# A change to a kernel

A Trainium2 kernel in raw Bass. Each change is traced through the code before it is run; then its result is given, and at the end why.

## The inputs

From the reference program:

~~~python
D_MODEL = 1024
BATCH = 1
SEQ = 256
DEPTH = 2
N_A_LAYERS = DEPTH // 2
N_B_LAYERS = DEPTH - N_A_LAYERS
CONV_WIDTH = 3
D_FF = 2816
N_HEADS = 8
QK_NOPE_DIM = 128
QK_ROPE_DIM = 64
V_HEAD_DIM = 128
Q_LORA_RANK = 512
KV_LORA_RANK = 256
ROPE_THETA = 10000.0
RMS_EPS = 1e-6
Q_BLOCK = 128
DEPTH_2 = 1
GRID_W = 64
CTX_LEN = 256
N_MIXERS = 3
EPS = 1e-6
D_FF_2 = 4 * D_MODEL
N_DIRS = 2
GLA_HEADS = 4
GLA_DK = D_MODEL // 2
GLA_DV = D_MODEL
GLA_HK = GLA_DK // GLA_HEADS
GLA_HV = GLA_DV // GLA_HEADS
GLA_IN = 2 * GLA_DK + 2 * GLA_DV
GLA_GATE_RANK = 16
GLA_TAU = 16.0
GLA_CHUNK = 64
MLSTM_HEADS = 4
MLSTM_INNER = 2 * D_MODEL
MLSTM_HD = MLSTM_INNER // MLSTM_HEADS
MLSTM_QKV_BLOCK = 4
MLSTM_N_BLOCKS = MLSTM_INNER // MLSTM_QKV_BLOCK
MLSTM_CONV = 4
MLSTM_CHUNK = 64
POOL_WINDOWS = (2, 4, 8, 16)
POOL_GROUP = D_MODEL // len(POOL_WINDOWS)
_drawn_inputs = setup_inputs
def setup_inputs(seed=0):
    out = dict(first_inputs(seed))
    for name, value in second_inputs(seed + 1).items():
        if name != "x":
            out[name + "_2"] = value
    return out
def setup_inputs(seed=0):
    import zlib
    import numpy as np
    out = dict(_drawn_inputs(seed))
    spreads = {}
    factors = {'b_mix_norm': 8.0,
     'b_q_norm': 8.0,
     'kv_in_norm': 8.0,
     'kv_norm': 8.0,
     'ffn_norm': 3.268,
     'final_norm': 2.715,
     'ada_b_2': 3.254,
     'norm1_g_2': 6.989,
     'norm2_g_2': 19.681,
     'gla_b_a_2': 6.241,
     'gla_g_head_2': 8.0,
     'final_g_2': 7.732}
    for name, (base, spread) in spreads.items():
        noise = np.random.default_rng([zlib.crc32(name.encode()), seed]).standard_normal(out[name].shape)
        drawn = base * np.exp(spread * noise) if base else spread * noise
        out[name] = jnp.asarray(drawn.astype(out[name].dtype))
    for name, factor in factors.items():
        out[name] = (out[name] * factor).astype(out[name].dtype)
    return out
~~~

## The kernel

This version passes the check below. Parts that the changes do not touch are left out, as marked.

~~~python
from contextlib import ExitStack, contextmanager
import numpy as np
import concourse.bass as bass
from concourse import mybir
F32 = mybir.dt.float32
F32R = mybir.dt.float32r
ALU = mybir.AluOpType
ACT = mybir.ActivationFunctionType
AX = mybir.AxisListType
P = 128
T = 256
D = 1024
DC = D // P
FF = 2816
FC = FF // P
HEADS = 8
HP = HEADS // 2
# ... lines 18 to 23 left out
QK_SCALE = (128 + 64) ** -0.5
GLA_SCALE = 128 ** -0.5
INV_TAU = 1.0 / 16.0
RING = 4
LEAD = 3
BLK = 8
LATE = 4
SIDE = 4
OUT_PARTS = ((0, 4), (4, 6), (6, 8))
# ... lines 33 to 51 stand in the diff
    late = iter([*range(2 * DC, 3 * DC), *range(4 * DC, 5 * DC)])
    for u, n in ((8, 1), (12, 1), (16, 1), (20, 1), (29, 1), (33, 1), (34, 1), (35, 1), (36, 1), (37, 1), (38, 2), (39, 2),
                 (40, 2)):
        after[PHASE_AT["ctx_gate"] + u] = [next(late) for _ in range(n)]
    for j in range(8):
        after[PHASE_AT["mlp_up"] + LEAD + 4 * j + 3] = [5 * DC + j]
# ... lines 58 to 64 left out
POS = [p for p, (kind, _) in enumerate(ORDER) if kind == "w"]
SIDE_TILES = [*range(DC, 2 * DC), *range(3 * DC, 4 * DC)]
# ... lines 67 to 72 stand in the diff
                  ("b_gate", 8), ("b_ada", 48), ("conv_mix", 3 * DC),
                  ("conv0", 3 * 2 * FC), ("conv1", 3 * 2 * FC)]:
    VEC[_name] = sum(n for _, n in VEC.values()), _n
NVEC = sum(n for _, n in VEC.values())
CST = {}
for _name, _n in [("ones", P), ("eps", P), ("ident", P), ("mask_f", 4 * P), ("mask_b", 2 * P),
                  ("sums_f", 3 * P), ("sums_b", 3 * P), ("halves", 4), ("all_but_bias", 1)]:
# ... lines 80 to 86 stand in the diff
    def __init__(self, eng):
# ... lines 88 to 101 left out
    def sig(self, ins, sem, by=1):
        self.n[sem.name] = self.n.get(sem.name, 0) + by
        ins.then_inc(sem, by)
# ... lines 105 to 108 left out
    def loop(self, times, per):
# ... lines 110 to 113 left out
        for name in {*self.n, *self.per}:
            k = self.n.get(name, 0) - self.start.get(name, 0)
            assert k == self.per.get(name, 0), (name, k, self.per.get(name, 0))
            self.n[name] = self.start.get(name, 0) + k * times
        self.i, self.per = None, {}
def at(t, k):
    return t[:, k * T:(k + 1) * T] if isinstance(k, int) else t[:, bass.ds(k * T, T)]
def ctx_chunks(beside, m):
    return [k for k in range(DC) if max(k - 1, 0) == m] if beside else []
def program(nc, stream, xT, ctxT, vec, cst, rot, wa2, crow, out):
    ctx = ExitStack()
    def sb(name, cols, dt=F32, stack=ctx, rows=P):
        return stack.enter_context(nc.sbuf_tensor(name, [rows, cols], dt))
    with ctx:
# ... lines 128 to 133 left out
        wa2s = sb("wa2s", D, rows=GATE_ROWS)
        wa2r = sb("wa2r", D, F32R, rows=GATE_ROWS)
        t1 = sb("t1", T, F32R, rows=GATE_ROWS)
# ... lines 137 to 148 left out
        xhi = sb("xhi", DC * T, F32R, stage)
        xlo = sb("xlo", DC * T, F32R, stage)
# ... lines 151 to 156 left out
        yhi = sb("yhi", FC * T, F32R, stage)
        ylo = sb("ylo", FC * T, F32R, stage)
# ... lines 159 to 176 left out
        qr = sb("qr", HP * T, F32, stage)
        kn = sb("kn", HEADS * T, F32, stage)
        kr = sb("kr", 2 * T, F32, stage)
# ... lines 180 to 195 left out
        rt = sb("rt", 4 * T, F32, stage)
# ... lines 197 to 236 left out
        ps = [ctx.enter_context(nc.psum_tensor(f"ps{i}", [P, 512], F32)) for i in range(8)]
# ... lines 238 to 241 left out
        def ev(name):
            if name not in named:
                named[name] = ctx.enter_context(nc.semaphore(name))
            return named[name]
# ... lines 246 to 250 left out
        pe_units = ev("pe_units")
        tile_read = ev("tile_read")
        xhi_ready = ev("xhi_ready")
        x_ready = ev("x_ready")
# ... lines 255 to 274 left out
        def rot_of(name):
            return rt_tab[:, ROT[name][0]:ROT[name][0] + ROT[name][1]]
# ... lines 277 to 281 left out
        def _(sp):
# ... lines 283 to 288 left out
            half = DC * T // 2
            sp.dma_start(vt[:, :], vec).then_inc(ev("gains"), 16)
            sp.dma_start(h[:, 0:half], xT[:, 0:half]).then_inc(ev("x_loaded0"), 16)
            load(0)
            sp.dma_start(h[:, half:], xT[:, half:]).then_inc(ev("x_loaded1"), 16)
# ... lines 294 to 308 left out
            sp.dma_start(rt_tab[:, :], rot).then_inc(ev("tables_late"), 16)
# ... lines 310 to 320 left out
            for name in ("down0", "down1"):
                first = POS[PHASE_AT[name]] // RING * RING
                with sp.Fori(0, (first - done) // RING) as g:
                    load_group(g * RING + done, g * RING + done - RING)
                done = -(-POS[PHASE_AT[name] + 3 * DC] // RING) * RING
# ... lines 326 to 330 left out
            for n, (first, last) in enumerate(OUT_PARTS):
                sp.wait_ge(ev("out_chunk"), n + 1)
                sp.dma_start(out[:, first * T:last * T], h[:, first * T:last * T]).then_inc(ev("stored"), 16)
# ... lines 334 to 339 stand in the diff
                pool.memset(unused, 0.0).then_inc(ev("zeros"), 1)
        @block.tensor
        def _(pe):
# ... lines 343 to 345 left out
            def tile_free(n, lag):
                if c.i is not None:
                    pe.wait_ge(tile_read, c.i * tiles_per[0] + (n - lag + 1))
                elif n - lag + 1 > 0:
                    pe.wait_ge(tile_read, n - lag + 1)
            def slot_of_next_unit():
# ... lines 352 to 354 left out
                if per and u >= PHASE_AT["mlp_down"]:
# ... lines 356 to 359 left out
            def units(n, K, hi, lo, sizes=(BLK,), lag=RING, chunks=None, then=None, after=0, final=None, both=None):
                blk, begin = 0, 0
                if chunks is not None and then is None:
                    pair = [slot_of_next_unit() for _ in range(2)]
                    for j in range(2):
                        tile_free(tile[0] + j, lag)
                    for k in range(K):
                        c.take(chunks)
                        for j, slot in enumerate(pair):
                            dst = ps[(tile[0] + j) % lag][:, 0:T]
                            w = slice(slot * D + k * P, slot * D + (k + 1) * P)
                            pe.matmul(dst, whi[:, w], at(hi, k), start=(k == 0), stop=False)
                            pe.matmul(dst, whi[:, w], at(lo, k), start=False, stop=False)
                            last = pe.matmul(dst, wlo[:, w], at(hi, k), start=False, stop=(k == K - 1))
                            if k == K - 1:
                                c.sig(last, pe_units)
                    blk, begin = 2 * K, 2
                for j in range(begin, n):
                    slot = slot_of_next_unit()
                    for b in range(sizes[j % len(sizes)]):
                        t, k = tile[0] + blk // K, blk % K
                        if k == 0:
                            tile_free(t, lag)
                        dst = ps[t % lag][:, 0:T]
                        w = slice(slot * D + b * P, slot * D + (b + 1) * P)
                        if chunks is not None and j == 0 and begin == 0:
                            c.take(chunks)
                        if final is not None and k >= K - LATE and (k == K - 1 or blk < K):
                            pe.wait_ge(y_ready, final - (K - 1 - k))
                        if both is None:
                            pe.matmul(dst, whi[:, w], at(hi, k), start=(k == 0), stop=False)
                            pe.matmul(dst, whi[:, w], at(lo, k), start=False, stop=False)
                        else:
                            halves = both[:, :].rearrange("p (s n) -> p s n", s=2)[:, :, k * T:(k + 1) * T]
                            pe.matmul(ps[t % lag][:, 0:2 * T], whi[:, w], halves, start=(k == 0), stop=False)
                        last = pe.matmul(dst, wlo[:, w], at(hi, k), start=False, stop=(k == K - 1))
                        blk += 1
                    c.sig(last, pe_units)
                    if then is not None and j == after:
                        then()
                tile[0] += blk // K
            def looped(times, n, K, hi, lo, sizes=(BLK,), lag=RING, final=None, both=None):
                t = tile[0]
                tiles_per[0] = sum(sizes[j % len(sizes)] for j in range(n)) // K
                with c.loop(times, {"unit": n, pe_units: n}):
                    units(n, K, hi, lo, sizes, lag, final=final, both=both)
                tile[0] = t + times * tiles_per[0]
            def moving(parts, hi, lo, between={}, n_tiles=4, banks=(0, 1, 2, 3)):
                for j, unit in enumerate(parts):
                    slot = slot_of_next_unit()
                    for half, (k, pair, first, final) in enumerate(unit):
                        w = slice(slot * D + half * 512, slot * D + (half + 1) * 512)
                        for tk in range(2):
                            t = tile[0] + 2 * pair + tk
                            dst = ps[banks[t % RING]][:, :]
                            tok = slice(k * T + tk * P, k * T + (tk + 1) * P)
# ... lines 416 to 420 left out
                    c.sig(last, pe_units)
# ... lines 422 to 426 left out
            def stat_of(pieces, width=T):
                c.n["root_ready"] = c.n.get("stat_ready", 0)
                c.again(root_ready)
                for k, piece in enumerate(pieces):
                    last = pe.matmul(STAT[:, 0:width], ones, piece, start=(k == 0), stop=(k == len(pieces) - 1))
                c.sig(last, stat_ready)
            def stat():
                c.take(ssum_ready, 8)
                stat_of([ssum[:, 0:T]])
            def column_stat_of(pieces):
                c.n["root_ready"] = c.n.get("stat_ready", 0)
                c.again(root_ready)
                for tk in range(2):
                    for k, piece in enumerate(pieces):
# ... lines 441 to 456 left out
            units(3 * DC, DC, xhi, xlo, chunks=x_ready, then=first_stat, after=1)
            units(DC, DC, yhi, ylo, chunks=y_ready)
            units(4, DC, xhi, xlo, chunks=x_ready, then=stat)
            looped(FC // 2 - 1, 4, DC, xhi, xlo)
# ... lines 461 to 477 stand in the diff
                slot = slot_of_next_unit()
# ... lines 479 to 486 stand in the diff
                        pe.matmul(dst, whi[:, w], at(chi, k), start=(k == 0), stop=False)
                        pe.matmul(dst, whi[:, w], at(clo, k), start=False, stop=False)
                        last = pe.matmul(dst, wlo[:, w], at(chi, k), start=False, stop=(k == RQ - 1))
# ... lines 490 to 500 stand in the diff
                    keys = (q + 1) * P
                    pe.matmul(o, qn[:, hd * T + q * P:hd * T + (q + 1) * P], kn[:, hd * T:hd * T + keys],
                              start=(q == 0), stop=False)
                    pe.matmul(o, qr[:, hd // 2 * T + q * P:hd // 2 * T + (q + 1) * P],
                              kr[:, hd % 2 * T:hd % 2 * T + keys], start=False, stop=False)
# ... lines 506 to 513 left out
                    last = pe.transpose(ps[5 + hd % 2][:, s * P:(s + 1) * P], sm[:, o:o + P], ident)
                last.then_inc(ev("turned"), 1)
# ... lines 516 to 521 stand in the diff
                pe.matmul(o[:, 0:T], vv[:, hd * P:(hd + 1) * P], pt[:, p0:p0 + T], start=True, stop=False)
                pe.matmul(o[:, P:T], vv[:, D + hd * P:D + (hd + 1) * P], pt[:, p0 + T:p0 + 3 * P], start=False, stop=True)\
                    .then_inc(ev("head_out"), 1)
            pair = []
            def out_chunk(k):
                if k == 0:
                    pair.extend(slot_of_next_unit() for _ in range(2))
                c.take(x_ready)
                for j, slot in enumerate(pair):
                    dst = ps[j][:, 0:T]
                    w = slice(slot * D + k * P, slot * D + (k + 1) * P)
                    pe.matmul(dst, whi[:, w], at(ohi, k), start=(k == 0), stop=False)
                    pe.matmul(dst, whi[:, w], at(olo, k), start=False, stop=False)
                    last = pe.matmul(dst, wlo[:, w], at(ohi, k), start=False, stop=(k == HEADS - 1))
# ... lines 536 to 555 stand in the diff
                    if hd + 2 < HEADS:
# ... lines 557 to 559 left out
            out_chunk(6)
            pe.wait_ge(ev("ctx_summed"), 2)
            stat_of([csq_c[:, 0:T], csq_c[:, T:2 * T]])
            out_chunk(7)
            tile[0] += 2
            units(DC - 2, DC, ohi, olo)
            units(4, DC, xhi, xlo, chunks=x_ready, then=stat)
            looped(FC // 2 - 1, 4, DC, xhi, xlo)
            c.take(y_ready, FC - LATE)
            c.n["y_ready"] += LATE
            looped(2, 12, FC, yhi, ylo, (8, 8, 6), final=c.n["y_ready"])
# ... lines 571 to 619 left out
            units(1, DC, zhi, zlo)
# ... lines 621 to 629 left out
            units(2, DC, xhi, xlo, chunks=x_ready)
            units(2, DC, xhi, xlo)
# ... lines 632 to 706 left out
            pe.wait_ge(ev("zeros"), 2)
# ... lines 708 to 747 left out
        def _(act):
# ... lines 749 to 751 left out
            def hi(n=1):
                for _ in range(n):
                    u = c.n.get("hi_ready", 0)
                    if u >= UNITS:
                        return
                    s = u % RING
                    pos, step = c.position(u, c.per.get("hi_ready", 0))
                    r = pos % RING
                    assert step % RING == 0
                    landed = 16 * (pos // RING + 1)
                    if step:
                        landed = c.i * (16 * step // RING) + landed
                    act.wait_ge(raw_ready[r], landed)
                    if u >= RING:
                        act.wait_ge(pe_units, c.value(hi_ready, 1 - RING))
                    c.sig(act.activation(whi[:, s * D:(s + 1) * D], raw[:, r * D:(r + 1) * D], ACT.Copy), hi_ready)
# ... lines 768 to 815 left out
            def resid(units_per, gain, gained=None, beside_ctx=False, ahead=0, last_square=None):
# ... lines 817 to 819 left out
                def four(i):
                    for m in range(4):
# ... lines 822 to 829 left out
                        if gain:
                            c.sig(act.activation(at(xhi, i * 4 + m), at(h, i * 4 + m), ACT.Copy,
# ... lines 832 to 848 left out
            def first_half(n):
                act.wait_ge(ev(f"x_loaded{n}"), 16)
                for k in range(4 * n, 4 * n + 4):
                    c.sig(act.activation(at(xhi, k), at(h, k), ACT.Copy, scale=col("g_mix0", k)), xhi_ready)
            def first_squares(n):
                half = slice(n * 4 * T, (n + 1) * 4 * T)
                act.activation(x_sq[:, half], h[:, half], ACT.Square).then_inc(ev("x_squares"), 1)
# ... lines 856 to 883 left out
            c.n["tile_read"] = 3 * DC
# ... lines 885 to 898 left out
            hi()
# ... lines 900 to 906 stand in the diff
            act.activation(khi[:, :], kf[:, :], ACT.Copy).then_inc(ev("khi_ready"), 1)
# ... lines 908 to 916 left out
            act.wait_ge(pe_units, PHASE_AT["uq"])
            for n in range(2):
                for tk in range(2):
# ... lines 920 to 930 stand in the diff
                act.wait_ge(ev("negmax"), hd + 1)
# ... lines 932 to 946 left out
            def ctx_square(b):
                half = slice(b * D, (b + 1) * D)
                act.activation(csq_c[:, half], c32[:, half], ACT.Square).then_inc(ev("ctx_squares"), 1)
            heads_out(0)
            act.wait_ge(ev("tables_late"), 32)
            act.activation(eye_r[:, :], ident, ACT.Copy).then_inc(ev("mask_parts"), 1)
            act.activation(mask_r[:, :], rot_of("mask_s"), ACT.Copy).then_inc(ev("mask_parts"), 1)
            hi()
            act.wait_ge(ev("ctx_loaded"), 16)
            ctx_square(0)
# ... lines 957 to 975 stand in the diff
                if hd == 5:
                    hi()
                if hd + 2 < HEADS:
                    exps(hd + 2)
                if hd in (1, 2):
                    head_hi(hd - 1)
                if hd == HEADS - 2:
                    act.activation(spare[:, 0:1], ones[:, 0:1], ACT.Sqrt)
            head_hi(HEADS - 1)
            sqrt_stat(D)
            c.n["tile_read"] += 8 + 4
# ... lines 987 to 998 left out
            tile = [sum(n for n in (3 * DC, DC, 2 * FC, DC, 4, 4, 8, 4, DC, 2 * FC, DC))]
            c.n["pe_units"] = PHASE_AT["ctx_gate"]
            def result(n_units, width=T):
                if n_units:
                    c.take(pe_units, n_units)
# ... lines 1004 to 1010 left out
            def gate_parts(n, d):
# ... lines 1012 to 1015 left out
                for b in range(2):
                    half = slice(b * 512, (b + 1) * 512)
                    act.activation(za[d][:, half], ps[5 + b][:, :], ACT.Abs).then_inc(ev("gate_abs"), 1)
                    last = act.activation(zm[d][:, half], ps[5 + b][:, :], ACT.Relu, scale=-1.0)
# ... lines 1020 to 1047 left out
            def queries(m):
# ... lines 1049 to 1051 left out
            def state_out(d):
                act.wait_ge(ev("state_out"), d + 1)
                for half in range(2):
                    last = act.activation(state[:, d * D + half * 512:d * D + (half + 1) * 512],
                                          ps[STATE_BANKS[d][half]][:, :], ACT.Copy)
# ... lines 1057 to 1191 left out
        def _(dve):
            c = Counts(dve)
            tile = [0]
            def lo(n=1):
                for _ in range(n):
                    u = c.n.get("unit", 0)
                    if u >= UNITS:
                        return
                    w = slice(u % RING * D, (u % RING + 1) * D)
                    pos = c.n.get("slots_done", 0)
                    assert ORDER[pos] == ("w", u)
                    r = slice(pos % RING * D, (pos % RING + 1) * D)
                    c.take(hi_ready)
                    c.sig(dve.tensor_tensor(wlo[:, w], raw[:, r], whi[:, w], ALU.subtract), slots_done)
                    c.n["unit"] = u + 1
            def link(ins):
                c.sig(ins, seq_dve)
                c.again(seq_dve)
# ... lines 1210 to 1287 left out
            def dot():
                ada_dot(ORDER[c.n["slots_done"]][1])
            def lo_and_dots(n):
                for _ in range(n):
                    lo()
                    while ORDER[c.n["slots_done"]][0] == "a":
                        dot()
# ... lines 1295 to 1330 left out
            def resid(units_per, gain, gate=None, gained=False, ada_from=None, ada_ctx=True, beside_ctx=False, ada_ms=(0, 1, 2, 3),
# ... lines 1332 to 1344 left out
                def four(i):
# ... lines 1346 to 1362 left out
                    for m in range(4):
# ... lines 1364 to 1372 left out
                        if gate is None:
                            ins = dve.tensor_tensor(hm, r, hm, ALU.add)
                        else:
                            ins = dve.scalar_tensor_tensor(out=hm, in0=r, scalar=mod[:, bass.ds(i * 4 + (gate + m), 1)],
# ... lines 1377 to 1412 left out
            for width, n in ((4 * T, 1), (2 * T, 2)):
                dve.tensor_tensor(x_sq[:, 0:width], x_sq[:, 0:width], x_sq[:, width:2 * width], ALU.add)\
# ... lines 1415 to 1420 left out
            for i in range(2):
# ... lines 1422 to 1425 left out
                for j in range(4):
# ... lines 1427 to 1440 left out
                    link(tap_zero(j, vt_col(w)))
# ... lines 1442 to 1453 left out
            def latent_lo(first, last):
                for k in range(first, last):
                    c.take(xhi_ready)
                    c.sig(dve.scalar_tensor_tensor(out=at(olo, k), in0=at(h, k), scalar=col("g_mix1", k),
                                                   in1=at(ohi, k), op0=ALU.mult, op1=ALU.subtract), x_ready)
            def latent_out(dst):
                c.sig(dve.tensor_tensor(dst, result(1), rstd[:, :], ALU.mult), tile_read)
# ... lines 1461 to 1463 left out
            latent_out(at(kf, 0))
            latent_out(at(kf, 1))
            lo()
            latent_lo(4, 6)
# ... lines 1468 to 1481 stand in the diff
            reciprocal_root(rk)
# ... lines 1483 to 1486 left out
            latent_out(at(cf, 2))
            dve.wait_ge(ev("khi_ready"), 1)
            dve.tensor_tensor(klo[:, :], kf[:, :], khi[:, :], ALU.subtract).then_inc(ev("kv_latent"), 1)
# ... lines 1490 to 1495 stand in the diff
            keys(0)
# ... lines 1497 to 1505 left out
            dve.tensor_tensor(clo[:, :], cf[:, :], chi[:, :], ALU.subtract).then_inc(ev("q_latent"), 1)
# ... lines 1507 to 1520 stand in the diff
                dve.tensor_reduce(mx[:, m0:m0 + 1], bank[:, 0:P], AX.X, ALU.max, negate=True)
                dve.tensor_reduce(mx[:, m0 + 1:m0 + 2], bank[:, P:3 * P], AX.X, ALU.max, negate=True)\
                    .then_inc(ev("negmax"), 1)
            def weigh(hd):
                s0, m0 = hd % 3 * 3 * P, hd % 3 * 8
                dve.wait_ge(ev("exps"), hd + 1)
                link(dve.reciprocal(mx[:, m0 + 6:m0 + 8], mx[:, m0 + 4:m0 + 6]))
# ... lines 1528 to 1530 left out
            def head_lo(hd):
                c.take(xhi_ready)
                c.sig(dve.tensor_tensor(at(olo, hd), ps[4 + hd % 2 * 3][:, 0:T], at(ohi, hd), ALU.subtract), x_ready)
            def ctx_sum(n):
                width = D >> n
                dve.wait_ge(ev("ctx_squares") if n == 0 else ev("ctx_summed"), 2 if n == 0 else n)
# ... lines 1537 to 1554 stand in the diff
            head_lo(0)
            for hd in range(3, HEADS):
                weigh(hd)
                if hd + 1 < HEADS:
                    maxima(hd + 1)
# ... lines 1560 to 1566 stand in the diff
            ctx_sum(0)
            head_lo(HEADS - 2)
            ctx_sum(1)
            head_lo(HEADS - 1)
            c.n["pe_units"] = PHASE_AT["attn_out"]
# ... lines 1572 to 1583 left out
            link(dve.memset(pads, 0.0))
            ffn_up("conv1")
            resid(3, None, gained=True, ada_from=3 * DC, ada_ctx=False, beside_ctx=True, ada_ms=(0, 0, 1, 1))
            def modulated(src, g0, s0, lo_dst, units_after=(), factor=rstd[:, :]):
                for k in range(DC + 2):
# ... lines 1589 to 1591 left out
                    if k >= 2:
                        c.take(xhi_ready)
                        c.sig(dve.scalar_tensor_tensor(out=at(lo_dst, k - 2), in0=at(a32, k - 2),
                                                       scalar=mod[:, s0 + k - 2:s0 + k - 1],
                                                       in1=at(xhi if lo_dst is xlo else zhi, k - 2), op0=ALU.add,
                                                       op1=ALU.subtract), x_ready)
# ... lines 1598 to 1601 left out
            def softplus(n, d):
                i = 2 * n + d
                dve.wait_ge(ev("gate_ln"), i + 1)
                dve.tensor_tensor(zm[d][:, :], zm[d][:, :], za[d][:, :], ALU.add).then_inc(ev("softplus"), 1)
# ... lines 1606 to 1609 left out
            def decayed(d, units_between):
# ... lines 1611 to 1613 left out
                used = slice(CH * d, CH * (1 + d))
# ... lines 1615 to 1618 left out
                link(times(near, near, by_head(gq)))
# ... lines 1620 to 1622 left out
                link(times(edge[1], edge[1], by_head(second)[:, :, P:T]))
                lo_and_dots(units_between)
# ... lines 1625 to 1641 left out
            link(dve.tensor_tensor(gmod[:, 0:DC], gmod[:, 0:DC], vt[:, g:g + DC], ALU.mult))
# ... lines 1643 to 1648 left out
            def final_norm(k):
                ins = dve.scalar_tensor_tensor(out=at(h, k), in0=at(h, k), scalar=col("g_fin1", k), in1=first_rstd,
# ... lines 1651 to 1653 left out
            ctx_keys_at = c.n["tile_read"] + 3
# ... lines 1655 to 1687 left out
            def head_product(hd):
                dve.wait_ge(ev("gla_squares"), hd + 1)
                dve.wait_ge(tile_read, r_tiles + 2 * hd + 2)
                for vc in range(2):
                    k = 2 * hd + vc
                    ins = dve.scalar_tensor_tensor(out=at(rsil, k), in0=ps[5 + hd % 3][:, vc * T:(vc + 1) * T],
# ... lines 1694 to 1707 left out
            r_tiles = c.n["tile_read"] + 1 + 2 + 1 + GH + GH + 4 + 4
# ... lines 1709 to 1717 left out
            lo_and_dots(1)
            lo()
            gla_mask(3)
            c.n["pe_units"] = PHASE_AT["gla_out"]
            tiles_here = 1 + 2 + 1 + GH + GH + 4 + 4 + DC
            tile[0] += tiles_here
            c.n["tile_read"] += tiles_here
# ... lines 1725 to 1732 left out
            modulated(h, DC, 3 * DC, xlo, factor=RSTD)
# ... lines 1734 to 1750 left out
            c.n["pe_units"] += MC
            clear_sum()
            def mlp_down(first, last=False):
                for m in range(2):
                    lo(4)
                    c.take(pe_units, 4)
                    hm = at(h, first + m)
                    for half in range(2):
                        ins = dve.scalar_tensor_tensor(out=hm, in0=ps[m][:, half * T:(half + 1) * T],
                                                       scalar=mod[:, 5 * DC + first + m:5 * DC + first + m + 1]
                                                       if isinstance(first, int) else mod[:, bass.ds(first + (5 * DC + m), 1)],
                                                       in1=hm, op0=ALU.mult, op1=ALU.add)
                        if half == 0:
                            link(ins)
# ... lines 1765 to 1767 left out
            with c.loop(DC // 2 - 1, {hi_ready: 8, "unit": 8, slots_done: 8, pe_units: 8, tile_read: 2, sq_ready: 2,
# ... lines 1769 to 1772 left out
            for first, last in OUT_PARTS:
# ... lines 1774 to 1776 left out
                dve.tensor_tensor(part, part, factor, ALU.mult).then_inc(ev("out_chunk"), 1)
def columns(v, n):
    return v.reshape(n, P).T
def feature_major(x):
    return x.T.reshape(DC, P, T).transpose(1, 0, 2).reshape(P, DC * T)
def tiles(w, order=None, pad=0):
    K, M = w.shape[0] // P, w.shape[1] // P
    b = w.reshape(K, P, M, P).transpose(2, 0, 1, 3)
    if order is not None:
        b = b[order]
    if pad:
        b = np.concatenate([b, np.zeros((M, pad, P, P), w.dtype)], 1)
    return b.reshape(-1, P, P)
def wide(w):
    K, M = w.shape[0] // P, w.shape[1] // 512
    return w.reshape(K, P, M, 4, P).transpose(2, 0, 3, 1, 4).reshape(-1, P, P)
def lay_out(a):
    gu = np.stack([np.arange(FC), FC + np.arange(FC)], 1).reshape(-1)
# ... lines 1795 to 1807 stand in the diff
    parts = [
        tiles(a["a_w_in"][0], chb), tiles(a["a_w_out"][0]),
        tiles(a["ffn_w_up"][0], gu), tiles(a["ffn_w_down"][0], pad=2),
# ... lines 1811 to 1818 stand in the diff
        tiles(a["gla_w_o_2"][0]), tiles(a["mlp_w1_2"][0]), tiles(a["mlp_w2_2"][0]),
    ]
    blocks = np.concatenate(parts)
    weights = blocks.reshape(UNITS, BLK, P, P).transpose(0, 2, 1, 3).reshape(UNITS, P, D)
    ada = a["ada_w_2"][0].T.reshape(ADA_TILES, P, D)
    stream = np.stack([weights[n] if kind == "w" else ada[n] for kind, n in [*ORDER, *(("a", t) for t in SIDE_TILES)]])
    def conv(w, order):
        n = w.shape[1] // P
        return w.reshape(3, n, P)[:, order].transpose(2, 1, 0).reshape(P, 3 * n)
    vec = np.concatenate([
# ... lines 1829 to 1831 left out
        columns(a["norm2_g_2"][0], 8), columns(a["final_g_2"], 8), columns(a["gla_g_head_2"][0].reshape(-1), 8),
        columns(a["gla_b_a_2"][0].reshape(-1), 8), columns(a["ada_b_2"][0], 48), conv(a["a_conv"][0], np.arange(DC)), conv(a["ffn_conv"][0], gu),
        conv(a["ffn_conv"][1], gu)], 1)
    row, colm = np.arange(P)[:, None], np.arange(P)[None, :]
    one = np.ones((P, P), np.float32)
    hidden = np.where(colm <= row, 0.0, -1e30)
    upper, lower = (row <= colm) * one, (row >= colm) * one
    eye, half = np.eye(P), P // 2
    late = (row >= half) * one
    from_middle = upper * late - (lower - eye) * (1 - late) * (colm < half)
    to_middle = (lower * (1 - late)) * (colm < half) - (upper - eye) * late
    cst = np.concatenate([one, np.float32(EPS) * one, eye, upper, one, one, upper, lower, lower,
                          lower - eye, from_middle, upper, lower, to_middle, upper - eye,
# ... lines 1845 to 1855 stand in the diff
        wa2[row:row + 16, 0:512], wa2[row + 16:row + 32, 512:1024] = w2[0], w2[1]
    wa2[96:98] = a["gla_b_a_2"][0].reshape(-1)
    crow = np.broadcast_to(np.concatenate([a["c_2"][0], a["c_ctx_2"]])[None, :], (P, 2 * D))
    return {"stream": stream, "xT": feature_major(a["x"][0]), "ctxT": feature_major(a["ctx_2"][0]), "vec": vec,
            "cst": cst, "rot": rotary, "wa2": wa2, "crow": crow}
def kernel(**inputs):
    import concourse.bacc as bacc
    from concourse.bass_utils import run_bass_kernel_spmd
    arrays = {k: np.ascontiguousarray(v) for k, v in lay_out({k: np.asarray(v) for k, v in inputs.items()}).items()}
# ... lines 1865 to 1869 left out
    return got.reshape(P, DC, T).transpose(1, 0, 2).reshape(D, T).T.reshape(1, T, D)
~~~

## The check

Each version is built for the chip and then run in the instruction-level simulator with its race detector on. The run must end, and the outputs must be finite and agree with the reference within bounds. A version can fail by a data race, a semaphore race, a deadlock, NaN or inf, wrong values, a read of memory that it has not written, or a refusal by the build. The simulator fills memory that was never written with NaN and refuses most reads of bytes that still belong to an earlier tile.

## Change 1, to the kernel above

~~~diff
--- before.py
+++ after.py
@@ -33,19 +33,19 @@
 WARM = 12
 TABLES_AT = 12
 GATE_ROWS = 3 * 32 + 2
-PHASES = [("mix_in", 3 * DC), ("mix_out", DC), ("up0", 2 * FC), ("down0", 3 * DC), ("dkv", 4), ("dq", 4),
-          ("ukv", 4), ("uq", 8), ("attn_out", DC), ("up1", 2 * FC), ("down1", 3 * DC),
+PHASES = [("mix_in", 3 * DC), ("mix_out", DC), ("up0", 2 * FC), ("down0", 3 * DC), ("dkv", 3), ("dq", 4),
+          ("ukv", 4), ("uq", 6), ("attn_out", DC), ("up1", 2 * FC), ("down1", 3 * DC),
           ("ctx_gate", 1), ("ctx_k", 4), ("gate", 1), ("gla_q", 4), ("gla_k", 4), ("gla_v", 8), ("ctx_v", 8),
           ("gla_r", 8), ("gla_out", DC), ("mlp_up", MC), ("mlp_down", MC)]
 UNITS = sum(n for _, n in PHASES)
 ADA_TILES = 6 * DC
 PHASE_AT = {name: sum(n for _, n in PHASES[:i]) for i, (name, _) in enumerate(PHASES)}
-assert PHASE_AT["up0"] % RING == 0 and PHASE_AT["up1"] % RING == 0 and LEAD == RING - 1
+assert PHASE_AT["up0"] % RING == 0 and LEAD == RING - 1
 def stream_order():
     after = {}
     for j in range(DC):
         after[LEAD + 3 * j + 2] = [j]
-    for u, n in ((PHASE_AT["uq"] + 6, 1), (PHASE_AT["uq"] + 7, 1), (PHASE_AT["attn_out"], 1), (PHASE_AT["attn_out"] + 1, 1),
+    for u, n in ((PHASE_AT["uq"] + 4, 1), (PHASE_AT["uq"] + 5, 1), (PHASE_AT["attn_out"], 1), (PHASE_AT["attn_out"] + 1, 1),
                  (PHASE_AT["attn_out"] + 2, 4)):
         first = sum(len(t) for v, t in after.items() if PHASE_AT["uq"] <= v < u)
         after[u] = list(range(first, first + n))
@@ -67,6 +67,7 @@
 SIDE_BEHIND = {PHASE_AT["down0"] + u: s for s, u in enumerate((0, 2, 4, 6, 10, 13, 16, 18))}
 SIDE_BEHIND |= {PHASE_AT["down1"] + u: DC + s for s, u in enumerate((1, 2, 4, 5, 11, 12, 14, 15))}
 assert sorted([n for kind, n in ORDER if kind == "a"] + SIDE_TILES) == sorted([*range(ADA_TILES), *range(DC)])
+HEAD_UNITS, ROTARY_UNITS = (0, 2, 3, 5), (1, 4)
 VEC = {}
 for _name, _n in [("g_mix0", 8), ("g_ffn0", 8), ("g_kvin", 8), ("g_mix1", 8), ("g_q", 4), ("g_kv", 2),
                   ("g_ffn1", 8), ("g_fin1", 8), ("g_n1", 8), ("g_n2", 8), ("g_fin2", 8), ("g_head", 8),
@@ -80,7 +81,7 @@
     CST[_name] = sum(n for _, n in CST.values()), _n
 NCST = sum(n for _, n in CST.values())
 ROT = {}
-for _name, _n in [("mask_s", 2 * P), ("cos_q", T), ("sin_q", T), ("cos_a", T), ("sin_a", T), ("cos_b", T), ("sin_b", T)]:
+for _name, _n in [("mask_s", 2 * P), ("cos_q", T), ("sin_q", T), ("cos_k", T), ("sin_k", T), ("swap", P)]:
     ROT[_name] = sum(n for _, n in ROT.values()), _n
 NROT = sum(n for _, n in ROT.values())
 class Counts:
@@ -334,6 +335,9 @@
             sp.wait_ge(ev("stored"), 16 * len(OUT_PARTS))
         @block.gpsimd
         def _(pool):
+            pool.wait_ge(pe_units, PHASE_AT["dkv"])
+            pool.memset(kr[P // 2:P, 0:T], 0.0).then_inc(ev("key_zeros"), 1)
+            pool.memset(kr[0:P // 2, T:2 * T], 0.0).then_inc(ev("key_zeros"), 1)
             pool.wait_ge(ev("first_stat"), 1)
             for d in range(2):
                 unused = kz[d][:, :].rearrange("p (n t) -> p n t", t=P)[:, :, CH * (1 - d):CH * (2 - d)]
@@ -461,17 +465,21 @@
             c.take(y_ready, FC - LATE)
             c.n["y_ready"] += LATE
             looped(2, 12, FC, yhi, ylo, (8, 8, 6), final=c.n["y_ready"])
-            units(4, DC, xhi, xlo, chunks=x_ready, then=stat)
+            units(3, DC, xhi, xlo, chunks=x_ready, then=stat)
+            tile[0] += 1
             def kv_stat():
                 pe.wait_ge(ev("kv_squares"), 1)
                 stat_of([at(ksq, k) for k in range(RK)])
             units(4, DC, ohi, olo, chunks=x_ready, then=kv_stat, after=1)
+            pe.wait_ge(ev("key_products"), 1)
+            pe.matmul(ps[7][:, 0:T], rot_of("swap"), at(rt, 3), start=True, stop=True).then_inc(ev("key_swapped"), 1)
             pe.wait_ge(ev("kv_latent"), 1)
             units(1, RK, khi, klo)
             pe.wait_ge(ev("q_squares"), 1)
             stat_of([at(csq, k) for k in range(RQ)])
             units(1, RK, khi, klo)
             assert tile[0] % RING == 0
+            pe.wait_ge(ev("key_sums"), 2)
             moving([[(k, n, k == 0, k == RK - 1) for n in range(2)] for k in range(RK)], khi, klo, banks=VALUE_BANKS)
             pe.wait_ge(ev("q_latent"), 1)
             def query_unit(n):
@@ -479,8 +487,10 @@
                 for j in range(2):
                     if n == 0:
                         pe.wait_ge(tile_read, tile[0] - 2 * RING + j + 1)
+                    elif n in (2, 5):
+                        pe.wait_ge(ev("rotary_read"), 4 * (n // 5) + 2 * (j + 1))
                     else:
-                        pe.wait_ge(ev("rotary_read") if n % 2 == 0 else ev("heads_read"), (n - 1) // 2 * 2 + j + 1)
+                        pe.wait_ge(ev("heads_read"), 2 * (n // 2 if n == 1 else n - 2) + j + 1)
                     for k in range(RQ):
                         dst = ps[j][:, 0:T]
                         w = slice(slot * D + (j * RQ + k) * P, slot * D + (j * RQ + k + 1) * P)
@@ -490,11 +500,15 @@
                     if j == 0:
                         last.then_inc(ev("query_half"), 1)
                 c.sig(last, pe_units)
+            def swap(g):
+                pe.wait_ge(ev("rotary_read"), 4 * (g + 1))
+                pe.matmul(ps[4][:, 0:2 * T], rot_of("swap"), rt[:, 0:2 * T], start=True, stop=True)\
+                    .then_inc(ev("swapped"), 1)
             def scores(hd):
                 if hd >= 2:
                     pe.wait_ge(ev("exps"), hd - 1)
                 pe.wait_ge(ev("heads_read"), hd + 1)
-                pe.wait_ge(ev("queries"), hd // 2 + 1)
+                pe.wait_ge(ev("queries"), hd // 4 + 1)
                 bank = ps[2 + hd % 2]
                 for q in range(2):
                     o = bank[:, q * P:q * P + (q + 1) * P]
@@ -516,6 +530,8 @@
             x_before = c.n["x_ready"]
             def values(hd):
                 pe.wait_ge(ev("turned_read"), hd + 1)
+                if hd == 0:
+                    pe.wait_ge(ev("queries"), 2)
                 if hd >= 2:
                     pe.wait_ge(x_ready, x_before + hd - 1)
                 o, p0 = ps[4 + hd % 2 * 3], hd % 2 * 3 * P
@@ -536,20 +552,23 @@
                     if k == HEADS - 1:
                         c.sig(last, pe_units)
             assert tile[0] % RING == 0
-            for n in range(4):
+            for n in range(3):
                 query_unit(n)
+            swap(0)
+            query_unit(3)
             pe.wait_ge(tile_read, tile[0])
             pe.wait_ge(ev("mask_parts"), 2)
             scores(0)
             scores(1)
             for hd in range(HEADS + 1):
-                if hd < 4:
-                    query_unit(4 + hd)
-                elif hd == 4:
-                    pe.wait_ge(ev("rotary_read"), HEADS)
-                    out_chunk(0)
-                    out_chunk(1)
-                else:
+                if hd == 0:
+                    query_unit(4)
+                elif hd == 1:
+                    swap(1)
+                    query_unit(5)
+                elif hd >= 3:
+                    if hd == 3:
+                        pe.wait_ge(ev("heads_read"), HEADS)
                     out_chunk(hd - 3)
                 if hd < HEADS:
                     turn(hd)
@@ -900,7 +919,7 @@
             latent_hi(6, 8)
             c.take(tile_read, 2)
             act.activation(ksq[:, :], kf[:, :], ACT.Square).then_inc(ev("kv_squares"), 1)
-            hi(2)
+            hi()
             sqrt_stat(RK * P)
             hi()
             act.wait_ge(ev("kv_normed"), 1)
@@ -920,11 +939,12 @@
                     act.activation(vv[:, tk * D + n * 512:tk * D + (n + 1) * 512], ps[VALUE_BANKS[2 * n + tk]][:, :], ACT.Copy)                        .then_inc(tile_read, 1)
             hi()
             def heads_out(p):
+                n = HEAD_UNITS[p]
                 for j in range(2):
                     if j == 0:
-                        act.wait_ge(ev("query_half"), 2 * p + 1)
+                        act.wait_ge(ev("query_half"), n + 1)
                     else:
-                        act.wait_ge(pe_units, PHASE_AT["uq"] + 2 * p + 1)
+                        act.wait_ge(pe_units, PHASE_AT["uq"] + n + 1)
                     act.activation(at(qn, 2 * p + j), ps[j][:, 0:T], ACT.Copy, scale=QK_SCALE)\
                         .then_inc(ev("heads_read"), 1)
             def exps(hd):
@@ -957,19 +977,19 @@
             hi()
             ctx_square(1)
             heads_out(1)
-            hi()
             for half in range(2):
                 act.activation(t1[96:GATE_ROWS, half * P:(half + 1) * P], ones[96:GATE_ROWS, :], ACT.Copy)
             act.activation(wa2r[:, :], wa2s[:, :], ACT.Copy, scale=cst_of("all_but_bias")[0:GATE_ROWS, :])\
                 .then_inc(ev("gate_weights"), 1)
             hi()
+            heads_out(2)
             exps(0)
             exps(1)
             for hd in range(HEADS):
-                if hd in (0, 2):
-                    heads_out(2 + hd // 2)
+                if hd == 2:
+                    heads_out(3)
                 turned_out(hd)
-                if hd in (0, 1, 2):
+                if hd in (0, 1):
                     hi()
                 if hd >= 3:
                     head_hi(hd - 1)
@@ -1468,14 +1488,11 @@
             lo()
             latent_out(at(rt, 0))
             latent_lo(6, 8)
-            latent_out(at(rt, 1))
-            lo()
             dve.wait_ge(ev("tables_late"), 32)
             c.again(tile_read)
-            for half, names in enumerate((("cos_a", "sin_a"), ("cos_b", "sin_b"))):
-                dve.tensor_tensor(at(rt, 2), at(rt, 0), rot_of(names[0]), ALU.mult)
-                link(dve.tensor_tensor(at(rt, 3), at(rt, 1), rot_of(names[1]), ALU.mult))
-                link(dve.tensor_tensor(at(kr, half), at(rt, 2), at(rt, 3), ALU.add))
+            dve.tensor_tensor(at(rt, 3), at(rt, 0), rot_of("sin_k"), ALU.mult).then_inc(ev("key_products"), 1)
+            tile[0] += 1
+            c.sig(dve.tensor_tensor(at(rt, 2), at(rt, 0), rot_of("cos_k"), ALU.mult), tile_read)
             latent_out(at(cf, 0))
             latent_out(at(cf, 1))
             lo()
@@ -1490,6 +1507,12 @@
             lo()
             latent_out(at(cf, 3))
             lo(2)
+            dve.wait_ge(ev("key_zeros"), 2)
+            dve.wait_ge(ev("key_swapped"), 1)
+            for half in range(2):
+                rows = slice(half * P // 2, (half + 1) * P // 2)
+                dve.tensor_tensor(kr[rows, half * T:(half + 1) * T], rt[rows, 2 * T:3 * T], ps[7][rows, 0:T], ALU.add)\
+                    .then_inc(ev("key_sums"), 1)
             def keys(u):
                 for m in range(4):
                     c.sig(dve.tensor_copy(at(kn, 4 * u + m), result(m == 0)), tile_read)
@@ -1507,14 +1530,21 @@
             lo()
             tile[0] += 4
             c.n["tile_read"] += 4
-            def rotary(p):
-                dve.wait_ge(ev("query_half"), 2 * p + 2)
-                dve.tensor_tensor(at(rt, 2), ps[0][:, 0:T], rot_of("cos_q"), ALU.mult).then_inc(ev("rotary_read"), 1)
-                dve.wait_ge(pe_units, PHASE_AT["uq"] + 2 * p + 2)
-                dve.tensor_tensor(at(rt, 3), ps[1][:, 0:T], rot_of("sin_q"), ALU.mult).then_inc(ev("rotary_read"), 1)
-                dve.wait_ge(ev("rotary_read"), 2 * p + 2)
-                dve.tensor_tensor(at(qr, p), at(rt, 2), at(rt, 3), ALU.add).then_inc(ev("queries"), 1)
-                dve.wait_ge(ev("queries"), p + 1)
+            def rotary_products(g):
+                n = ROTARY_UNITS[g]
+                for j in range(2):
+                    if j == 0:
+                        dve.wait_ge(ev("query_half"), n + 1)
+                    else:
+                        dve.wait_ge(pe_units, PHASE_AT["uq"] + n + 1)
+                    for k, name in ((0, "sin_q"), (2, "cos_q")):
+                        dve.tensor_tensor(at(rt, j + k), ps[j][:, 0:T], rot_of(name), ALU.mult)\
+                            .then_inc(ev("rotary_read"), 1)
+            def rotary_sums(g):
+                dve.wait_ge(ev("swapped"), g + 1)
+                dve.wait_ge(ev("rotary_read"), 4 * (g + 1))
+                dve.tensor_tensor(qr[:, 2 * g * T:2 * (g + 1) * T], rt[:, 2 * T:4 * T], ps[4][:, 0:2 * T], ALU.add)\
+                    .then_inc(ev("queries"), 1)
             def maxima(hd):
                 m0, bank = hd % 3 * 8, ps[2 + hd % 2]
                 dve.wait_ge(ev("scores"), hd + 1)
@@ -1537,18 +1567,19 @@
                 dve.tensor_tensor(csq_c[:, 0:width], csq_c[:, 0:width], csq_c[:, width:2 * width], ALU.add)\
                     .then_inc(ev("ctx_summed"), 1)
             lo()
-            rotary(0)
-            lo(2)
-            rotary(1)
+            rotary_products(0)
+            lo()
+            rotary_sums(0)
+            dot()
             maxima(0)
             lo_and_dots(1)
             maxima(1)
             weigh(0)
             weigh(1)
+            rotary_products(1)
             lo_and_dots(1)
             maxima(2)
-            lo_and_dots(1)
-            rotary(2)
+            rotary_sums(1)
             weigh(2)
             maxima(3)
             lo_and_dots(1)
@@ -1560,7 +1591,6 @@
                 head_lo(hd - 2)
                 if hd == 3:
                     lo()
-                    rotary(3)
                 if hd < HEADS - 1:
                     dot()
             lo()
@@ -1795,13 +1825,12 @@
     chb = np.stack([DC + np.arange(DC), 2 * DC + np.arange(DC), np.arange(DC)], 1).reshape(-1)
     dkv = a["w_dkv"]
     rot = dkv[:, 256:320]
-    swap = np.concatenate([rot[:, 32:], rot[:, :32]], 1)
-    dkv = np.concatenate([dkv[:, :256], rot, rot, swap, swap], 1)
+    dkv = np.concatenate([dkv[:, :256], rot, rot], 1)
     ukv = a["w_ukv"].reshape(256, HEADS, 2, P)
     uq = a["b_w_uq"][0].reshape(512, HEADS, 192)
     qrot = uq[:, :, 128:]
-    qswap = np.concatenate([qrot[..., 32:], qrot[..., :32]], -1)
-    q_pairs = np.stack([qrot.reshape(512, HP, P), qswap.reshape(512, HP, P)], 2).reshape(512, 2 * HP * P)
+    q_heads = tiles(np.ascontiguousarray(uq[:, :, :128]).reshape(512, D)).reshape(HP, BLK, P, P)
+    q_rot = tiles(np.ascontiguousarray(qrot).reshape(512, HP * P)).reshape(HP // 2, BLK, P, P)
     win = a["gla_w_in_2"][0]
     gla = {"q": win[:, 0:512], "k": win[:, 512:1024], "v": win[:, 1024:2048], "r": win[:, 2048:3072]}
     wa1 = np.concatenate([*a["gla_w_a1_2"][0]] * 3 + [np.zeros((D, 32), win.dtype)], 1)
@@ -1811,8 +1840,7 @@
         tiles(dkv), tiles(a["b_w_dq"][0]),
         tiles(np.ascontiguousarray(ukv[:, :, 0]).reshape(256, D)),
         ukv[:, :, 1].reshape(2, P, 8, P).transpose(0, 2, 1, 3).reshape(-1, P, P),
-        np.stack([tiles(np.ascontiguousarray(uq[:, :, :128]).reshape(512, D)).reshape(HP, BLK, P, P),
-                  tiles(q_pairs).reshape(HP, BLK, P, P)], 1).reshape(-1, P, P),
+        np.concatenate([q_heads[0], q_rot[0], q_heads[1], q_heads[2], q_rot[1], q_heads[3]]),
         tiles(a["b_w_o"][0]), tiles(a["ffn_w_up"][1], gu), tiles(a["ffn_w_down"][1], pad=2),
         tiles(wa1), wide(gla["k"]), tiles(wa1), tiles(gla["q"]), tiles(gla["k"]), wide(gla["v"]), wide(gla["v"]),
         tiles(gla["r"]),
@@ -1845,11 +1873,10 @@
                           (1 - late)[:, 0:1], one[:, 0:1], late[:, 0:1], one[:, 0:1], one[:, 0:1] - eye[:, 96:97]], 1).astype(np.float32)
     inv = (1.0 / (np.float32(10000.0) ** (np.arange(0, 64, 2, dtype=np.float32) / np.float32(64)))).astype(np.float32)
     ang = (np.arange(T, dtype=np.float32)[None, :] * inv[:, None]).astype(np.float32)
-    cos = np.concatenate([np.cos(ang)] * 2)
-    sin = np.concatenate([-np.sin(ang), np.sin(ang)])
-    none = np.zeros((64, T), np.float32)
-    rotary = np.concatenate([hidden, hidden] + [np.concatenate(p) for p in (
-        (cos * QK_SCALE, cos * QK_SCALE), (sin * QK_SCALE, sin * QK_SCALE), (cos, none), (sin, none), (none, cos), (none, sin))], 1).astype(np.float32)
+    cos = np.concatenate([np.cos(ang)] * 4)
+    sin = np.concatenate([np.sin(ang), -np.sin(ang)] * 2)
+    swap = np.eye(P).reshape(2, 2, P // 4, P)[:, ::-1].reshape(P, P)
+    rotary = np.concatenate([hidden, hidden, cos * QK_SCALE, sin * QK_SCALE, cos, sin, swap], 1).astype(np.float32)
     w2 = a["gla_w_a2_2"][0]
     wa2 = np.zeros((GATE_ROWS, D), w2.dtype)
     for row in (0, 32, 64):
~~~

### Trace

1. Hunks in order.
   - PHASES: dkv 4→3, uq 8→6, and the `up1` alignment assert narrowed.
   - Stream order: two ada tiles move to uq+4 and uq+5.
   - HEAD_UNITS and ROTARY_UNITS are new; ROT gains `swap` and drops two tables.
   - Pool: two memsets on `kr`, with `key_zeros`.
   - PE: three dkv units plus a phantom tile, a key swap into ps[7], `key_sums`, new query waits, `swap(g)` into ps[4], and a new head loop.
   - ACT: three `hi()` dropped, `heads_out` moved.
   - DVE: key products and sums, `rotary_products`, `rotary_sums`, three `lo` dropped.
   - Host: dkv, uq and rotary layout.

2. Unit counts. dkv=100, dq=103, ukv=107, uq=111, attn_out=117, up1=125, down1=169, ctx_gate=193. Host blocks: dkv has 384 columns, 3×8 = 24 blocks = 3 units. The uq concatenation gives six groups of 8 blocks. Both agree with PHASES.

3. Does up1 at 125 break the looped slots? Slots are `u % RING`, and `looped` steps by 4, 8 or 12, so each slot repeats per trip. `hi` asserts `step % RING == 0` on positions. SP rounds with `// RING * RING`, which allows an unaligned start. The SP remainder lines are left out.

4. Query layout. `q_rot` is 16 blocks in 2 units; unit g holds pairs 2g and 2g+1, which are heads 4g..4g+3. `rotary_sums(g)` writes `qr[:, 2g*T:2(g+1)*T]`, and scores wait `hd // 4 + 1`. These match.

5. Rotary mathematics. The new sine table is [sin, -sin] per 64 rows, and `swap` exchanges 32-row blocks within 64. First half: the other half times -sin; second half: the first half times +sin. That equals the old [-sin, sin] on swapped inputs. QK_SCALE is in both query tables. The swap matrix is symmetric, so lhsT.T changes nothing.

6. dkv tiles. PE writes tiles T0..T0+2, then `tile[0] += 1`. DVE emits kf0, kf1 and rt0, then `tile[0] += 1`, and the cosine product signals tile_read as a fourth. dq tile T0+7 needs tile_read ≥ T0+4, which that signal supplies. `tile[0] % RING == 0` survives, and the ACT constant (…4, 4, 8, 4…) still counts four.

7. Key path. DVE waits tables_late 32 and `c.again(tile_read)`, writes rt3 and raises key_products. PE waits for it, so the swap table and rt3 have landed. The matmul has fp32 operands from SBUF, N=256, into one bank. DVE waits key_swapped before reading ps[7]. It also reads rt2; PE had waited tile_read T0+4 in dq before that matmul, so the cosine write is covered too. Halves use partitions 0–63 and 64–127 in all three operands, with one PSUM input.

8. kr coverage. Zeros: rows 64–127 of columns 0:T and rows 0–63 of T:2T. Sums fill the complement. DVE waits key_zeros 2 and PE waits key_sums 2 before `moving`, so the scores read finished bytes. Could Pool's early write hit bytes of an older stage? It waits pe_units ≥ 100, when every down0 matmul, the last reader of yhi/ylo, is complete. The stage allocation and the resid scratch are partly left out, so this is only closed for PE readers.

9. Is ps[7] the STAT bank? `stat_of(csq_c)` runs between out_chunk(6) and out_chunk(7), when head 7 in ps[7] need not have been read, so STAT being ps[7] would already collide in the passing code. VALUE_BANKS is left out; if it holds 7, the key_sums wait protects the reader.

10. ps[0]/ps[1] waits.
   - n=1: heads_read 1, 2 (heads_out(0)).
   - n=2: rotary_read 2, 4.
   - n=3: heads_read 3, 4.
   - n=4: heads_read 5, 6.
   - n=5: rotary_read 6, 8.

   Each product pair raises rotary_read twice per bank, so 2 means both reads of ps[0] are done. out_chunk(0) waits heads_read 8, the read of unit 5.

11. ps[4]. swap(0) waits rotary_read 4; PE has also waited heads_read 2, and ACT issues that after its value copies on a strict FIFO queue. The q statistic was consumed before q_latent. swap(1) follows scores(0), which waited queries 1, so sums(0) has read. values(0) reuses ps[4] and waits queries 2, closing sums(1).

12. rt reuse, now that the old `queries` self-wait is gone. products(1) overwrites rt0..3. swap(0)'s read is ordered by swapped 1. sums(0)'s read is ordered because maxima(0) waits scores(0), which waited queries 1. For products(0), key_swapped covers the PE read; the key_sums reads go through PE's wait on key_sums and the later query_half.

13. ACT and DVE counts. Three `hi()` removed: `hi(2)`→`hi()`, after heads_out(1), and at hd=2. Three `lo` removed: after rt1, in `lo(2)`→`lo()`, and one lo_and_dots. DVE sequence: uq+3, uq+4, dot, uq+5 with dot, ao with dot, ao+1 with dot, then ao+2 by `lo()` and four dots for hd=3..6, then ao+3. This matches the `after` table, including the explicit `dot()`.

14. Can it deadlock? With hd5 as hi(ao+3), hi(ao) before heads_out(2) needs unit 2, which needs products(0), placed after lo(uq+3). heads_out(2) needs unit 3, behind swap(0), which needs only rotary_read 4. scores(0) needs sums(0), which follows lo(uq+4) and swapped 1. At hd=0, unit 4 needs heads_read 6: already issued. At hd=1, swap(1) needs products(1), after weigh(1); values(0) needs sums(1), after maxima(2), whose scores(2) was issued at hd=0 (the values order within the trip is left out). hi(ao+2) at ACT hd=1 needs unit uq+4: done.

15. Raw ring. With uq+3 at position X, ao is X+5 and reuses X+1 (uq+4); ao+1 at X+7 reuses X+3 (uq+5); ao+2 at X+9 reuses X+5, consumed before maxima(2); ao+3 at X+14 reuses X+10, the first loop dot. None closes a cycle.

16. Out chunks. At hd=3 chunk 0 needs head_lo(0), after maxima(3), whose scores(3) came at hd=1. At hd=4 chunk 1 needs head_lo(1), after maxima(4), scores at hd=2. At hd=8 chunk 5, then 6 and 7: eight chunks in all. Slots ao and ao+1 are done before head_lo(0).

17. Weighing. No fault emerges. The riskiest new accesses are Pool's early memset of kr, held by `pool.wait_ge(pe_units, PHASE_AT["dkv"])`, and ps[4], held by `queries` 2. Left over are the unseen stage overlap and the SP loop lines. The version is expected to pass.

Verdict before the run: it passes the check (chance of passing: 82 in 100).

### Result

The version passed the check. It also gave the right result on a Trainium2 chip.

## Why change 1 passed

A near version deadlocked:

~~~text
DeadlockException: Deadlock detected!
simulate(): machine quiescent with 31 timeline(s) still parked — deadlock:
  core 0 I-2406: parked on SemWait { wait: SyncWait { sync_type: semaphore, id: 114, ant_name: Some("x_ready"), wait_mode: sem_ge_imm, wait_value: Some(34), wait_reg: None }, receive_overhead_ns: 29 }
  core 0 I-411: parked on SemWait { wait: SyncWait { sync_type: semaphore, id: 138, ant_name: Some("first_stat"), wait_mode: sem_ge_imm, wait_value: Some(1), wait_reg: None }, receive_overhead_ns: 35 }
[cut]
~~~

From that version to this one:

~~~diff
--- before.py
+++ after.py
@@ -990,8 +990,10 @@
                     heads_out(3)
                 turned_out(hd)
-                if hd in (0, 1, 2):
+                if hd in (0, 1):
                     hi()
                 if hd >= 3:
                     head_hi(hd - 1)
+                if hd == 5:
+                    hi()
                 if hd + 2 < HEADS:
                     exps(hd + 2)
~~~

The tightest place is the fetch of `attn_out`+3 (unit 120) on ScalarE. In the stream order, `attn_out`+2 is followed by four ada tiles. Unit 120 is therefore fourteen positions after `uq`+3, and it reuses the raw slot of the first of those ada tiles. VectorE frees that slot with `dot()` in the trip hd=3, after `head_lo(hd - 2)`, which is `head_lo(1)`. That in turn waits for `head_hi(1)`, which ScalarE issues in its trip hd=2.

With one `hi()` removed after `heads_out(1)`, the loop's calls take units 118, 119 and 120. The near version placed the third at hd=2, before `head_hi(hd - 1)`. ScalarE then waited in `act.wait_ge(raw_ready[r], landed)` for a slot whose release needed a `head_hi` behind that wait. The printed message shows `x_ready` at 34 and `first_stat` parked. The first is likely PE waiting for `head_lo(1)`, the second Pool further down; the message does not name the ScalarE wait.

This version has `if hd in (0, 1):` and puts the third call at `if hd == 5:`, which the kernel before the change has and the near version lacks. By then `head_hi(1)` and `exps(3)` are long issued, so the first dot can run. The rule comes from the code: a blocking wait on an in-order queue must not precede the instruction that its release needs.

The trace in hindsight. The forecast was right. Steps 13 and 15 came nearest: they recount the queue and find that "ao+3 at X+14 reuses X+10, the first loop dot", which recounts correctly. Step 15 then closes with "None closes a cycle" without following that dot back through `head_lo(1)` to `head_hi(1)`, the chain that makes hd=5 safe and hd=2 fatal. Step 14 only takes "hd5 as hi(ao+3)" as given. Step 3 rests on left-out SP lines, step 8 on left-out stage allocation, and step 9 on an inference about STAT and VALUE_BANKS. The result settles these for the check, and the chip run gave the right result.

To carry over. When a change removes units from a shared ring and shifts which prefetch call takes which unit, find for each call the instruction that frees its slot, and check that nothing this release needs stands behind the call on the same in-order queue.
